# A change to a kernel

A Trainium2 kernel in raw Bass. Each change is traced through the code before it is run; then its result is given, and at the end why.

## The inputs

From the reference program:

~~~python
D_MODEL = 1024
BATCH = 1
SEQ = 128
DEPTH = 2
DEC_BATCH = 1
DEC_SEQ = 512
PAST_LEN = 128
GRID_W = 64
HEAD_DIM = 64
MLA_HEADS = 6
MLA_Q_LORA = 256
MLA_KV_LORA = 128
MLA_NOPE = 64
MLA_ROPE = 32
MLA_V = 64
NA_HEADS = 4
NA_WIN_ROWS = 8
NA_WIN_COLS = 16
GQA_HEADS = 6
GQA_KV_HEADS = 2
MIX_W = MLA_HEADS * MLA_V + NA_HEADS * HEAD_DIM + GQA_HEADS * HEAD_DIM
D_FF = -(-8 * D_MODEL // (3 * 256)) * 256
ROPE_THETA = 10000.0
Q_BLOCK = 128
EPS = 1e-6
NEG_INF = -1e30
OFF_CKV = MLA_Q_LORA
OFF_KROPE = OFF_CKV + MLA_KV_LORA
OFF_NA = OFF_KROPE + MLA_ROPE
OFF_GQA = OFF_NA + 3 * NA_HEADS * HEAD_DIM
OFF_GK = OFF_GQA + GQA_HEADS * HEAD_DIM
OFF_GV = OFF_GK + GQA_KV_HEADS * HEAD_DIM
IN_COLS = OFF_GV + GQA_KV_HEADS * HEAD_DIM
kernel_name = 'hybrid_mla_natten_gqa_diffusion_step'
~~~

The reference program's inputs, by name, type and shape:

~~~text
x_prompt: float32 [1, 128, 1024]
x_sample: float32 [1, 512, 1024]
cache_mla_ckv: float32 [1, 2, 128, 128]
cache_mla_krope: float32 [1, 2, 128, 32]
cache_na_k: float32 [1, 2, 128, 4, 64]
cache_na_v: float32 [1, 2, 128, 4, 64]
cache_gqa_k: float32 [1, 2, 128, 2, 64]
cache_gqa_v: float32 [1, 2, 128, 2, 64]
c: float32 [1, 1024]
c_ctx: float32 [1024]
w_ada: float32 [2, 1024, 6144]
b_ada: float32 [2, 6144]
norm_mix_g: float32 [2, 1024]
norm_ffn_g: float32 [2, 1024]
w_in: float32 [2, 1024, 1824]
mla_q_norm_g: float32 [2, 256]
mla_kv_norm_g: float32 [2, 128]
w_q_up: float32 [2, 256, 576]
w_kv_up: float32 [2, 128, 768]
na_rpb: float32 [2, 4, 15, 31]
gqa_q_norm_g: float32 [2, 64]
gqa_k_norm_g: float32 [2, 64]
w_out: float32 [2, 1024, 1024]
w_gate: float32 [2, 1024, 2816]
w_up: float32 [2, 1024, 2816]
w_down: float32 [2, 2816, 1024]
final_norm_g: float32 [1024]
~~~

## The kernel

This version passes the check below. Parts that the changes do not touch are left out, as marked.

~~~python
from contextlib import ExitStack
import concourse.bass as bass
from concourse import mybir
F32 = mybir.dt.float32
F32R = mybir.dt.float32r
ALU = mybir.AluOpType
ACT = mybir.ActivationFunctionType
AX = mybir.AxisListType
P = 128
DM = 1024
KD = DM // P
LAT, CTX, T = 512, 128, 640
HALF = T // 2
NT = T // P
# ... lines 15 to 17 left out
OFF_CKV, OFF_KR, OFF_NA = 256, 384, 416
NA_Q, NA_K, NA_V = OFF_NA, OFF_NA + 256, OFF_NA + 512
OFF_G = OFF_NA + 768
G_K = OFF_G + 384
G_V = OFF_G + 512
# ... lines 23 to 27 left out
NADA = 48
# ... lines 29 to 34 left out
KEYS = 768
WIN = 713
MLA_SCALE = 96.0 ** -0.5
HD_SCALE = 0.125
HEADS = [("na", h) for h in range(4)] + [("mla", h) for h in range(6)] + [("gqa", h) for h in range(6)]
PAIR_TILE = [3, 4, 0, 1, 2, 5, 6, 7]
NH = len(HEADS)
NP = NH // 2
UNITS = 5 * NH
TS = 5 * NH + NP
NA_M = [(0, 1), (0, 2), (1, 3), (2, 3)]
NA_OFF = [0, 256, 640, 1024]
NA_COLS = 1280
def na_range(m):
    if m == 4:
# ... lines 50 to 60 stand in the diff
def prep_steps(g):
    kind, h = HEADS[g]
    if kind == "mla":
        s = [("Qa", g), ("Qb", g), ("Ka", g), ("Kb", g)]
        if h < 2:
            s.append(("Kpe", g))
        return s
    return [("Ka", g), ("Qa", g), ("Qb", g)] if key_slot(g)[1] else [("Qa", g), ("Qb", g)]
def schedule():
    def prep(g):
        steps = [("BM", g)] if g < NH and HEADS[g][0] == "na" else []
        if g < NH:
# ... lines 73 to 78 left out
    def spread(steps, first, count, leave=()):
        places = [i for i in range(2 * count) if i not in leave]
        for n, st in enumerate(steps):
            extra[2 * first + places[n * len(places) // len(steps)]].append(st)
    for g in range(NH):
# ... lines 84 to 87 left out
    spread([("GZ", t) for t in range(NT)], 25, 18)
    order = [("BM", 0)]
    trans = []
    for g in range(NH):
        trans += [("T", g, m) for m in range(5)]
    for n in range(slots):
        if n < 5 * NH:
            order.append(("S", n // 5, n % 5))
# ... lines 96 to 111 stand in the diff
HEAD0 = [("M",) + s for s in prep_steps(0)]
MISC = [s[1:] for s in HEAD0 + SCHED if s[0] == "M"]
# ... lines 114 to 119 stand in the diff
    return HEADS[2 * pair][0]
def v_at(pair):
    return pair if pair < 2 else pair - 3
def last_t_of(g):
    return T_AT[("T", g, 4)]
def build(nc, a, out):
    ctx = ExitStack()
    with ctx:
        def sem(name):
            return ctx.enter_context(nc.semaphore(name))
        def sb(name, shape, dt=F32, scope=ctx):
            return scope.enter_context(nc.sbuf_tensor(name, shape, dt))
# ... lines 132 to 137 stand in the diff
        coef = sb("coef", [P, 2, KD, 2])
        rstd = sb("rstd", [P, T])
        b_ada = sb("b_ada", [P, DEPTH, NADA])
        norm_g = sb("norm_g", [P, DEPTH, 2, KD])
        fin_g = sb("fin_g", [P, KD])
        qn_g = sb("qn_g", [P, DEPTH, 2])
        kv_g = sb("kv_g", [P, P])
        g8 = sb("g8", [P, 512])
        rope = sb("rope", [P, 4, 2, 96])
        mask = sb("mask", [P, NA_COLS // ROWS])
        ident = sb("ident", [P, P])
        ones = sb("ones", [P, P])
        stat = sb("stat", [P, NT, 10])
# ... lines 151 to 157 left out
        rsum = sb("rsum", [P, UNITS])
        rinv = sb("rinv", [P, UNITS])
# ... lines 160 to 207 left out
        V = sb("V", [P, 2, 2, 6, 192], F32R)
        K = sb("K", [P, 2, 2, KEYS], F32R)
        Q = sb("Q", [P, 2, 2, T], F32R)
        pT = sb("pT", [P, 2, 2, 512], F32R)
        probs = sb("probs", [P, 2, 4, T])
        probs_p = sb("probs_p", [P, 4, P])
        ztmp = sb("ztmp", [P, 512])
        wkv_raw = sb("wkv_raw", [P, KEYS])
        ps = ctx.enter_context(nc.psum_tensor("ps", [P, 8, 512], F32))
# ... lines 217 to 246 left out
        cstat = sem("cstat")
        cstat_ms = sem("cstat_ms")
        cstat_rms = sem("cstat_rms")
# ... lines 250 to 258 left out
        g_norm = sem("g_norm")
        g_roped = sem("g_roped")
        kv_out = sem("kv_out")
# ... lines 262 to 268 left out
        kc_hi = sem("kc_hi")
        v_hi = sem("v_hi")
        v_ready = sem("v_ready")
        s_ready = sem("s_ready")
        biased = sem("biased")
# ... lines 274 to 282 stand in the diff
        pv_done = sem("pv_done")
        o_hi = sem("o_hi")
        o_ready = sem("o_ready")
        wo_in = [sem(f"wo_in{i}") for i in range(2)]
        wo_hi = sem("wo_hi")
# ... lines 288 to 294 left out
        up_ready = sem("up_ready")
        dw_hi = sem("dw_hi")
        dw_ready = sem("dw_ready")
        gu_ps = sem("gu_ps")
        sl_ready = sem("sl_ready")
# ... lines 300 to 306 stand in the diff
        y_ready = sem("y_ready")
        passed_pe = sem("passed_pe")
        passed_sc = sem("passed_sc")
        passed_po = sem("passed_po")
        y_out = sem("y_out")
        XD = KD + FB * KD
        def settled(eng, passed):
            eng.sem_inc(passed, 1)
        block = ctx.enter_context(nc.Block())
        def v_slots(pair, q, t0, n):
            v = V[:, pair % 2, q, t0:t0 + n, :]
            return bass.AP(tensor=v.tensor, offset=v.offset, ap=[list(v.ap[0]), [192, n], [128, 2], [1, 64]])
        def v_sources(g, q):
            kind, h = HEADS[g]
            pair = g // 2
            res = []
            for slot in range(2):
                c0 = NA_V + 64 * (h + slot) if kind == "na" else G_V + 64 * ((h + slot) // 3)
                cc = 64 * (h + slot) if kind == "na" else 64 * ((h + slot) // 3)
                cache = vc_na if kind == "na" else vc_g
                d0 = 128 * slot
                res.append((V[:, pair % 2, q, 0:NT, d0:d0 + 64], z[:, 0:NT, c0:c0 + 64], V[:, pair % 2, 0, 0:NT, d0:d0 + 64]))
                res.append((V[:, pair % 2, q, 5, d0:d0 + 64], cache[:, cc:cc + 64], V[:, pair % 2, 0, 5, d0:d0 + 64]))
            return res
# ... lines 331 to 334 left out
        def ada_slot(l, t):
            ring, n = ring_of(l, t)
            slot = n % ring
            if slot < 2:
                where = ada_w[:, slot]
            elif l:
                where = ada_wf[:, slot - 2]
            elif slot < RING2:
                where = ada_wq[:, slot - 2]
            else:
                where = ada_w1[:, slot - RING2]
            return where, ada_in[slot], 16 * (len(slot_users(l, t)) + 1), l * NADA + t
        def slot_users(l, t):
            slot = ring_of(l, t)[1] % ring_of(l, t)[0]
            tiles = [(m, u) for m in range(l + 1) for u in range(t if m == l else NADA)]
            return [(m, u) for m, u in tiles if ring_of(m, u)[1] % ring_of(m, u)[0] == slot]
        def pT_at(n, q, c0, c1):
# ... lines 352 to 382 stand in the diff
                dst, arrived, _, _ = ada_slot(l, t)
                before = slot_users(l, t)
                if before:
                    m, u = before[-1]
                    sp.wait_ge(dots, 2 * (m * NADA + u + 1))
                sp.dma_start(dst, a["w_adaT"][l, t * P:(t + 1) * P, :]).then_inc(arrived, 16)
# ... lines 389 to 393 left out
            for l in range(DEPTH):
                if l == 0:
                    sp.dma_start(silu_c[:], a["cond"].unsqueeze(0).broadcast_to([P, 2, DM])).then_inc(cond_in, 16)
# ... lines 397 to 407 left out
                sp.dma_start(g8[:], a["g8"][l:l + 1, :].to_broadcast([P, 512])).then_inc(small_in, 16)
# ... lines 409 to 438 left out
                for o in range(KD):
# ... lines 440 to 443 left out
                    if o == 1:
                        sp.wait_ge(o_ready, l * 2 * NP + 2 * NP)
# ... lines 446 to 448 left out
                        if l + 1 < DEPTH:
                            sp.dma_start(silu_f[:], a["cond"].unsqueeze(0).broadcast_to([P, 2, DM])).then_inc(cond_in, 16)
# ... lines 451 to 471 left out
        def _(pe):
            def split_mm(dst, lh, ll, rh, rl, start, stop):
                pe.matmul(dst, lh, rh, start=start, stop=False, skip_group_check=True)
                pe.matmul(dst, lh, rl, start=False, stop=False, skip_group_check=True)
                return pe.matmul(dst, ll, rh, start=False, stop=stop, skip_group_check=True)
            def sum_squares(n):
                pe.wait_ge(acc_ready, n * (KD - 1))
                for j in range(2):
# ... lines 480 to 485 stand in the diff
                pe.wait_ge(done, l * per_layer + n)
            def misc_step(l, what, g):
                kind, h = HEADS[g]
                take7(l)
                settled(pe, passed_pe)
                if what in ("Qa", "Qb"):
                    if kind == "mla" and g == 4 and what == "Qa":
                        pe.wait_ge(q_roped, 8 * l + 8)
                    if kind == "gqa" and what == "Qa" and h == 0:
                        pe.wait_ge(g_roped, l * 4 + 4)
                        settled(pe, passed_pe)
                if what == "Qa" or (what == "Ka" and kind != "mla") or what == "Qb":
                    ts_ = range(4) if what != "Qb" else [4]
                    for t in ts_:
# ... lines 500 to 504 left out
                        else:
# ... lines 506 to 508 left out
                            if kind == "gqa" and what == "Ka" and h == 0 and t == 0:
                                pe.wait_ge(g_roped, l * 4 + 4)
                                pe.wait_ge(g_norm, l * NT + NT)
# ... lines 512 to 515 left out
                elif what in ("Ka", "Kb"):
                    c0, c1 = (0, LAT) if what == "Ka" else (LAT, KEYS)
# ... lines 518 to 524 left out
                else:
                    tiles = [0, 1, 2, 3] if what == "Va" else [4, 5]
                    for n, t in enumerate(tiles):
                        k0 = {4: 640, 5: LAT}.get(t, t * P)
                        src = [wkv[:, q, h * P:(h + 2) * P].rearrange("p (a b) -> p a b", a=2)[:, :, 64:P] for q in range(2)]
# ... lines 530 to 534 left out
            for l in range(DEPTH):
# ... lines 536 to 589 left out
                for s in SCHED:
                    if s[0] == "S":
# ... lines 592 to 596 left out
                        if u >= 2:
                            pe.wait_ge(exp_done, l * UNITS + u - 1)
# ... lines 599 to 608 left out
                        for n, (bank, c0, w, k0) in enumerate(parts):
                            dst = ps[:, bank, c0:c0 + w]
                            first = c0 == 0
                            if kind == "mla":
                                m = split_mm(dst, Q[0:96, gb, 0, qs], Q[0:96, gb, 1, qs], K[0:96, kb, 0, k0:k0 + w],
                                             K[0:96, kb, 1, k0:k0 + w], first, True)
                            else:
                                pe.matmul(dst, Q[:, gb, 0, qs], K[:, kb, 0, k0:k0 + w], start=first, stop=False,
                                          skip_group_check=True)
                                m = pe.matmul(dst, Q[:, gb, 0, qs], K[:, kb, 1, k0:k0 + w], start=False, stop=True,
                                              skip_group_check=True)
                        m.then_inc(s_ready, 1)
                    elif s[0] == "T":
                        _, g, mt = s
# ... lines 623 to 633 stand in the diff
                                m0, m1 = NA_M[i]
# ... lines 635 to 641 stand in the diff
                            pair, slot = g // 2, g % 2
                            if slot == 0 and mt == 0:
                                if kind_of_pair(pair) == "mla":
                                    pe.wait_ge(misc_done, l * NM + MISC_AT[("Vb", 2 * pair)] + 1)
                                else:
                                    pe.wait_ge(v_ready, l * NV + v_at(pair) + 1)
                                if pair > 0:
                                    pe.wait_ge(o_ready, l * 2 * NP + 2 * pair - 1)
                            pe.wait_ge(pT_ready, l * TS + n + 1)
                            vt = 5 if mt == 4 else mt
                            c0, c1 = a0 * P, (a1 + 1) * P
                            lh, ll = (V[:, pair % 2, q, vt, 64 * slot:64 * slot + P] for q in range(2))
                            m = split_mm(ps[:, 6, c0:c1], lh, ll, pT_at(n, 0, c0, c1), pT_at(n, 1, c0, c1),
# ... lines 655 to 667 stand in the diff
                            pe.wait_ge(pT_ready, l * TS + n + 1)
                            take7(l)
                            for slot in range(2):
                                lh, ll = (V[:, pair % 2, q, 4, 64 * slot:64 * slot + P] for q in range(2))
                                c0, c1 = slot * P, (slot + 1) * P
                                m = split_mm(ps[:, 7, 0:P], lh, ll, pT_at(n, 0, c0, c1), pT_at(n, 1, c0, c1),
                                             slot == 0, slot == 1)
                            m.then_inc(pv_done, 1)
                            prev7[0] = (o_ready, 2 * NP, 2 * pair + 2)
                        pending.append(pvp)
                    elif s[0] == "OP":
                        flush(1 if T_AT[("TP", s[1])] + 1 < TS else 0)
                    elif s[0] == "M":
                        misc_step(l, *s[1:])
                pe.wait_ge(o_ready, l * 2 * NP + 2 * NP)
# ... lines 683 to 739 left out
        def _(sc):
# ... lines 741 to 768 left out
            def misc_hi_part(l, what, g):
# ... lines 770 to 773 left out
                hi = 96 if kind == "mla" else 64
                scale = MLA_SCALE if kind == "mla" else HD_SCALE
# ... lines 776 to 791 left out
                else:
                    pair = g // 2
# ... lines 794 to 796 left out
                    dst = v_slots(pair, 0, t0, n)
                    i = sc.activation(dst, ps[:, 7, 0:n * P].rearrange("p (t a b) -> p t a b", t=n, a=2), ACT.Copy)
                i.then_inc(misc_hi, 1)
            def exponentials(l, u):
# ... lines 801 to 806 left out
                if i == 4:
                    if g >= 4:
                        sc.wait_ge(pT_ps, l * TS + T_AT[("TP", g // 2 - 2)] + 1)
                    src, dst = ps[:, bk, 0:P], probs_p[:, g % 4, :]
                elif kind == "na":
                    w = (NA_M[i][1] - NA_M[i][0] + 2) * P
                    src, dst = ps[:, bk, 0:w], probs[:, g % 2, i, 0:w]
                else:
                    src = ps[:, bk:bk + 2, 0:HALF]
                    dst = probs[:, g % 2, i, :].rearrange("p (a b) -> p a b", a=2)
# ... lines 817 to 822 left out
            for l in range(DEPTH):
# ... lines 824 to 842 left out
                for c in range(IC):
# ... lines 844 to 852 left out
                    if c == 5:
                        sc.wait_ge(z_done, l * IC * NT + 2 * NT)
                        for t in range(NT):
                            sc.activation(rstd[:, 0:256], z[:, t, 0:256], ACT.Square, accum_out=stat[:, t, 0:1]).then_inc(act_own, 1)
# ... lines 857 to 861 left out
                        sc.activation(stat[:, :, 0:2], stat[:, :, 0:2], ACT.Sqrt).then_inc(cstat_rms, 1)
# ... lines 863 to 866 left out
                for e in range(4):
# ... lines 868 to 871 left out
                    if e < 2:
                        sc.activation(cqT[:, e, 0, 0:LAT], ps[:, e, :], ACT.Copy, scale=qn_g[:, l, e:e + 1]).then_inc(cT_hi, 1)
                    elif e == 2:
                        sc.activation(ckvT[:, 0, 0:LAT], ps[:, e, :], ACT.Copy).then_inc(cT_hi, 1)
                    else:
                        for q in range(2):
                            sc.activation(cqT[:, q, 0, LAT:T], ps[:, 3, q * P:(q + 1) * P], ACT.Copy, scale=qn_g[:, l, q:q + 1])
                        sc.activation(ckvT[:, 0, 640:KEYS], ps[:, 3, 2 * P:3 * P], ACT.Copy).then_inc(cT_hi, 1)
                misc_hi_part(l, "Qb", 0)
                for n in range(2 * NT):
                    t, j = n // 2, n % 2
                    sc.wait_ge(qm_ps, l * 2 * NT + n + 1)
                    sc.activation(qm[:, t, j * 288:(j + 1) * 288], ps[:, 4 + n % 3, 0:288], ACT.Copy).then_inc(qm_done, 1)
# ... lines 885 to 887 left out
                for s in SCHED:
                    if s[0] == "S":
                        for u in in_flight(S_AT[s], 1):
                            exponentials(l, u)
                    elif s[0] in ("T", "TP"):
                        n = T_AT[s]
                        if s[0] == "TP":
                            c0, c1 = 0, 2 * P
                        else:
# ... lines 897 to 913 stand in the diff
                        misc_hi_part(l, *s[1:])
                    elif s[0] == "WK":
                        sc.wait_ge(wkv_in, 16 * l + 16)
                        settled(sc, passed_sc)
                        sc.activation(wkv[:, 0], wkv_raw[:], ACT.Copy).then_inc(wqk_hi, 1)
                        sc.activation(ckvT[:, 0, LAT:640], kc_mla[:], ACT.Copy).then_inc(wqk_hi, 1)
                    elif s[0] == "GS":
# ... lines 921 to 923 left out
                        sc.activation(ztmp[:], z[:, t, OFF_G:G_V], ACT.Square).then_inc(gsq, 1)
                    elif s[0] == "GR":
                        sc.wait_ge(cstat_ms, 2 * l + 2)
                        sc.activation(stat[:, :, 2:10], stat[:, :, 2:10], ACT.Sqrt).then_inc(cstat_rms, 1)
                    elif s[0] == "V":
                        g = s[1]
                        pair = g // 2
                        if pair >= 2:
                            sc.wait_ge(pv_done, l * TS + T_AT[("TP", pair - 2)] + 1)
                        for dst, src, _ in v_sources(g, 0):
                            i = sc.activation(dst, src, ACT.Copy)
                        i.then_inc(v_hi, 1)
                for o in range(KD):
# ... lines 937 to 939 left out
                    sc.activation(wo[:, o % 2, 0], wo_raw[:, o % 2], ACT.Copy).then_inc(wo_hi, 1)
                    if o >= 3:
                        square(l, l * XD + 2, o - 3)
                def gw_split(b):
                    sc.wait_ge(gw_in, 32 * (l * FB + b) + 32)
                    for w in range(2):
                        sc.activation(gw[:, w, 0], gw_raw[:, w], ACT.Copy).then_inc(gw_hi, 1)
# ... lines 947 to 978 left out
        def _(ve):
            def f(t):
                return t.bitcast(F32)
            def lo(dst, src, hi):
                return ve.tensor_tensor(dst, src, f(hi), ALU.subtract)
# ... lines 984 to 1036 left out
            def residual(l, y, o, banks, part):
                ve.wait_ge(y_ps, y)
                for hf_, c0, c1, q in ((0, 0, HALF, 0), (1, HALF, LAT, 0), (1, LAT, T, 1)):
                    s0 = c0 - hf_ * HALF
# ... lines 1041 to 1044 left out
            def cached_keys(l, g):
                kind, h = HEADS[g]
                gb, (kb, new_keys) = g % 2, key_slot(g)
                if kind == "na":
                    n, src, r = g, kc_na[0:64, h, :], slice(0, 64)
                elif kind == "gqa" and new_keys:
                    n, src, r = 6 + kb, kc_g[0:64, h // 3, :], slice(0, 64)
                elif kind == "mla" and h < 2:
                    n, src, r = g, kc_pe[64:96, :], slice(64, 96)
# ... lines 1054 to 1059 left out
            def misc_lo_part(l, what, g):
# ... lines 1061 to 1063 left out
                if what in ("Qa", "Qb"):
                    c0, c1 = (0, LAT) if what == "Qa" else (LAT, T)
                    if kind == "mla":
                        r, dst, scale = slice(0, 96), Q[0:96, gb, 1, c0:c1], MLA_SCALE
                    else:
                        r, dst, scale = slice(0, 64), Q[64:P, gb, 0, c0:c1], HD_SCALE
# ... lines 1070 to 1082 left out
                else:
                    pair = g // 2
                    t0, n = (0, 4) if what == "Va" else (4, 2)
                    src = ps[:, 7, 0:n * P].rearrange("p (t a b) -> p t a b", t=n, a=2)
# ... lines 1087 to 1090 left out
            for l in range(DEPTH):
# ... lines 1092 to 1124 left out
                for t in range(NT):
                    ve.tensor_scalar(z[:, t, 0:256], z[:, t, 0:256], stat[:, t, 0:1], None, ALU.mult)
                    ve.scalar_tensor_tensor(out=z[:, t, OFF_CKV:OFF_KR], in0=z[:, t, OFF_CKV:OFF_KR],
                                            scalar=stat[:, t, 1:2], in1=kv_g[:], op0=ALU.mult, op1=ALU.mult).then_inc(c_norm, 1)
# ... lines 1129 to 1133 left out
                for e in range(4):
# ... lines 1135 to 1137 left out
                    if e < 2:
                        ve.scalar_tensor_tensor(out=cqT[:, e, 1, 0:LAT], in0=ps[:, e, :], scalar=qn_g[:, l, e:e + 1],
                                                in1=f(cqT[:, e, 0, 0:LAT]), op0=ALU.mult, op1=ALU.subtract).then_inc(cT_ready, 1)
                    elif e == 2:
                        lo(ckvT[:, 1, 0:LAT], ps[:, e, :], ckvT[:, 0, 0:LAT]).then_inc(cT_ready, 1)
                    else:
# ... lines 1144 to 1147 left out
                        lo(ckvT[:, 1, 640:KEYS], ps[:, 3, 2 * P:3 * P], ckvT[:, 0, 640:KEYS]).then_inc(cT_ready, 1)
# ... lines 1149 to 1151 left out
                for s in SCHED:
                    if s[0] == "S":
# ... lines 1154 to 1157 left out
                        ve.wait_ge(s_ready, l * UNITS + u + 1)
                        if i == 4:
                            src = ps[:, bk, 0:P]
                        elif kind == "na":
                            w = (NA_M[i][1] - NA_M[i][0] + 1) * P
                            if i == 0:
                                ve.wait_ge(bias_ready, l * 4 + g + 1)
                            ve.tensor_tensor(ps[:, bk, 0:w], ps[:, bk, 0:w], bias_h[:, g % 2, NA_OFF[i]:NA_OFF[i] + w],
                                             ALU.add).then_inc(biased, 1)
                            ve.wait_ge(biased, l * 16 + 4 * g + i + 1)
                            src = ps[:, bk, 0:w + P]
                        else:
# ... lines 1170 to 1176 stand in the diff
                            c0, c1 = 0, 2 * P
                        else:
# ... lines 1179 to 1185 stand in the diff
                        ve.wait_ge(o_hi, l * 2 * NP + 2 * s[1] + part + 1)
                        lo(hT[:, o, 1, c0:c1], ps[:, bank, 0:c1 - c0], hT[:, o, 0, c0:c1]).then_inc(o_ready, 1)
                    elif s[0] == "C":
                        cached_keys(l, s[1])
                    elif s[0] == "M":
                        misc_lo_part(l, *s[1:])
                    elif s[0] == "WK":
                        ve.wait_ge(wqk_hi, 3 * l + 3)
                        lo(wkv[:, 1], wkv_raw[:], wkv[:, 0])
                        lo(ckvT[:, 1, LAT:640], kc_mla[:], ckvT[:, 0, LAT:640]).then_inc(wkv_ready, 1)
                    elif s[0] == "GS":
                        t = s[1]
                        ve.wait_ge(gsq, l * NT + t + 1)
                        ve.tensor_reduce(stat[:, t, 2:10], ztmp[:].rearrange("p (h d) -> p h d", h=8), AX.X, ALU.add).then_inc(gstat, 1)
# ... lines 1200 to 1221 stand in the diff
                    if o >= 1:
                        residual(l, l * XD + o, o - 1, 2 + 2 * ((o - 1) % 3), 2)
                    if o >= 4:
                        add_square(l, 2 * l + 1, o - 3)
                def gate_lo(b):
                    ve.wait_ge(gw_hi, 2 * (l * FB + b) + 1)
                    lo(gw[:, 0, 1], gw_raw[:, 0], gw[:, 0, 0]).then_inc(gate_ready, 1)
                def up_lo(b):
                    ve.wait_ge(gw_hi, 2 * (l * FB + b) + 2)
                    lo(gw[:, 1, 1], gw_raw[:, 1], gw[:, 1, 0]).then_inc(up_ready, 1)
                def down_lo(b):
                    ve.wait_ge(dw_hi, l * FB + b + 1)
                    lo(dw[:, 1], dw_raw[:], dw[:, 0]).then_inc(dw_ready, 1)
# ... lines 1235 to 1244 left out
                def ffn_block(b, last):
                    base = (l * FB + b) * 4
                    def gated(j, hf_):
# ... lines 1248 to 1250 left out
                        ve.tensor_tensor(mm[:, hf_], sl[:, hf_], ps[:, 4 * j + 2 + hf_, 0:HALF], ALU.mult).then_inc(mm_ready, 1)
                    def act_lo(j, hf_):
                        ve.wait_ge(act_hi, base + 2 * j + hf_ + 1)
                        cols = slice(hf_ * HALF, (hf_ + 1) * HALF)
                        lo(act[:, j, 1, cols], mm[:, hf_], act[:, j, 0, cols]).then_inc(act_ready, 1)
# ... lines 1256 to 1288 left out
        def _(po):
# ... lines 1290 to 1303 left out
            def modulated(base, n):
                po.wait_ge(rstd_ready, n)
                for k in range(KD):
                    if k >= 2:
                        po.wait_ge(hf_ready, base + k - 1)
                        po.wait_ge(h_hi, base + k - 1)
                    po.tensor_tensor(tn[:, k % 2], x[:, k], rstd[:], ALU.mult).then_inc(tn_ready, 1)
            def window(l, h):
                v = a["rpb"][l, h, :]
                src = bass.AP(tensor=v.tensor, offset=v.offset, ap=[[15, 16], [1, 8], [1, WIN]])
                po.dma_start(win[:, 0:WIN], src).then_inc(win_in, 16)
            for l in range(DEPTH):
                modulated(l * 2 * KD, 2 * l + 1)
                po.wait_ge(z_done, l * IC * NT + IC * NT)
                window(l, 0)
                po.wait_ge(wi_ready, l * IC + IC)
# ... lines 1320 to 1324 left out
                for s in SCHED:
                    if s[0] == "BM":
                        h = s[1]
                        po.wait_ge(win_in, 16 * (4 * l + h + 1))
                        if h >= 2:
                            po.wait_ge(max_ready, l * UNITS + 5 * (h - 1))
                        for n in range(4):
# ... lines 1332 to 1335 left out
                            src = bass.AP(tensor=w.tensor, offset=w.offset + WIN - 1 - 15 * kc0,
                                          ap=[list(w.ap[0]), [-15, cols], [-1, ROWS]])
                            c0 = NA_OFF[n]
                            i = po.tensor_tensor(bias_h[:, h % 2, c0:c0 + cols * ROWS].rearrange("p (c r) -> p c r", r=ROWS), src,
                                                 mask[:, c0 // ROWS:c0 // ROWS + cols].unsqueeze(2).broadcast_to([P, cols, ROWS]),
                                                 ALU.add)
                        i.then_inc(bias_ready, 1)
                        if h + 1 < 4:
                            po.wait_ge(bias_ready, l * 4 + h + 1)
                            window(l, h + 1)
# ... lines 1346 to 1351 stand in the diff
                        if turned:
                            po.wait_ge(q_roped, l * 8 + turned)
                        if s[0] == "KR":
# ... lines 1355 to 1369 stand in the diff
                        if t:
                            po.wait_ge(g_roped, l * 4 + t)
                        rotate(l * OWN + 24 + 3 * t, 8, 64, view, rope[:, t, 0, 0:64], rope[:, t, 1, 0:64], tmp).then_inc(g_roped, 1)
                        po.wait_ge(g_roped, l * 4 + t + 1)
                modulated(l * 2 * KD + KD, 2 * l + 2)
def constants():
    import numpy as np
    t = np.arange(LAT)
# ... lines 1378 to 1396 left out
    return rope, mask, np.eye(P, dtype=np.float32)
def kernel(**inputs):
# ... lines 1399 to 1402 left out
    rope, mask, ident = constants()
# ... lines 1404 to 1407 left out
    arrays = {
# ... lines 1409 to 1415 left out
        "g8": np.concatenate([np.tile(g["gqa_q_norm_g"], (1, 6)), np.tile(g["gqa_k_norm_g"], (1, 2))], 1),
# ... lines 1417 to 1441 left out
~~~

## The check

Each version is built for the chip and then run in the instruction-level simulator with its race detector on. The run must end, and the outputs must be finite and agree with the reference within bounds. A version can fail by a data race, a semaphore race, a deadlock, NaN or inf, wrong values, a read of memory that it has not written, or a refusal by the build. The simulator fills memory that was never written with NaN and refuses most reads of bytes that still belong to an earlier tile.

## Change 1, to the kernel above

~~~diff
--- before.py
+++ after.py
@@ -50,11 +50,6 @@
         return 0, 3
     ns = [n for n in range(4) if NA_M[n][0] <= m <= NA_M[n][1]]
     return ns[0], ns[-1]
-def normaliser(g):
-    na = HEADS[g][0] == "na"
-    return {"pool": (0, 4) if na else (0, 1, 4), "act": (1, 2) if na else (2,), "dve": (3,)}
-def normalised(engine, g):
-    return sum(len(normaliser(h)[engine]) for h in range(g))
 def key_slot(g):
     kind, h = HEADS[g]
     return (h // 3, h % 3 == 0) if kind == "gqa" else (g % 2, True)
@@ -96,16 +91,16 @@
         k = n - 6
         prompt = k >= 10 and k % 10 == 0
         if prompt:
-            order += [("TP", k // 10 - 1), ("OL", k // 10 - 1)]
+            order.append(("TP", k // 10 - 1))
+        if n >= 12 and n % 10 == 2:
+            order.append(("RI", n // 10 - 1))
         order += extra[2 * n]
         if 0 <= k < len(trans):
             order.append(trans[k])
+        if n >= 14 and n % 10 == 4:
+            order.append(("RB", n // 10 - 1))
         if prompt:
-            order.append(("OP", k // 10 - 1))
-        for i in (1, 2):
-            g = (n - i - 3) // 5
-            if n >= i + 3 and (n - i - 3) % 5 == 0 and g < NH and i in normaliser(g)["act"]:
-                order.append(("N", g, i))
+            order += [("OS", k // 10 - 1), ("OL", k // 10 - 1), ("OP", k // 10 - 1)]
         order += extra[2 * n + 1]
     return order
 SCHED = schedule()
@@ -114,6 +109,8 @@
 MISC_AT = {s: n for n, s in enumerate(MISC)}
 NM = len(MISC)
 T_AT = {s: n for n, s in enumerate([s for s in SCHED if s[0] in ("T", "TP")])}
+TURNS = [s for s in SCHED if s[0] in ("T", "TP", "RB")]
+TURN_AT = {s: n for n, s in enumerate(TURNS)}
 S_AT = {s: n for n, s in enumerate([s for s in SCHED if s[0] == "S"])}
 NV = 5
 def kind_of_pair(pair):
@@ -132,6 +129,8 @@
         x = sb("x", [P, KD, T])
         s0 = ExitStack()
         pT3 = sb("pT3", [P, 2, 512], F32R, s0)
+        rwide = sb("rwide", [P, 5, P], F32, s0)
+        rope_t = sb("rope_t", [P, 6 * 32], F32, s0)
         s0.close()
         ada_w = sb("ada_w", [P, 2, DM])
         mod = sb("mod", [P, DEPTH, NADA, 2])
@@ -274,9 +273,10 @@
         max_ready = sem("max_ready")
         exp_done = sem("exp_done")
         rinv_ready = sem("rinv_ready")
-        p_ready = sem("p_ready")
-        p2_ready = sem("p2_ready")
-        p3_ready = sem("p3_ready")
+        rwide_ready = sem("rwide_ready")
+        rb_ready = sem("rb_ready")
+        rT_ready = sem("rT_ready")
+        o_scaled = sem("o_scaled")
         pT_ps = sem("pT_ps")
         pT_hi = sem("pT_hi")
         pT_ready = sem("pT_ready")
@@ -300,7 +300,7 @@
         mm_ready = sem("mm_ready")
         act_hi = sem("act_hi")
         act_ready = sem("act_ready")
-        dve_own = sem("dve_own")
+        gz_scaled = sem("gz_scaled")
         dots = sem("dots")
         pool_own = sem("pool_own")
         act_own = sem("act_own")
@@ -352,31 +352,16 @@
             return pT3[:, q, c0:c1] if n % 3 == 2 else pT[:, n % 3, q, c0:c1]
         def in_flight(u, lag):
             return ([u - lag] if u >= lag else []) + (list(range(UNITS - lag, UNITS)) if u == UNITS - 1 else [])
-        def reciprocals(ve, l, u):
-            for w in in_flight(u, 2):
-                ve.wait_ge(exp_done, l * UNITS + w + 1)
-                ve.reciprocal(rinv[:, w:w + 1], rsum[:, w:w + 1]).then_inc(rinv_ready, 1)
-                norm_unit(ve, "dve", l, w)
-        def norm_unit(eng, who, l, u):
-            g, i = u // 5, u % 5
-            if i not in normaliser(g)[who]:
-                return
-            kind = HEADS[g][0]
-            if i == 4:
-                t = probs_p[:, g % 4, :]
-            elif kind == "na":
-                t = probs[:, g % 2, i, 0:(NA_M[i][1] - NA_M[i][0] + 2) * P]
-            else:
-                t = probs[:, g % 2, i, :]
-            eng.wait_ge(rinv_ready, l * UNITS + u + 1)
-            if who == "act":
-                settled(eng, passed_sc)
-                eng.activation(t, t, ACT.Copy, scale=rinv[:, u:u + 1]).then_inc(p2_ready, 1)
-            elif who == "dve":
-                eng.tensor_scalar(t, t, rinv[:, u:u + 1], None, ALU.mult).then_inc(p3_ready, 1)
-            else:
-                settled(eng, passed_po)
-                eng.tensor_scalar(t, t, rinv[:, u:u + 1], None, ALU.mult).then_inc(p_ready, 1)
+        def bank_of(step):
+            return 4 + TURN_AT[step] % 2
+        def turned_away(l, step):
+            n = TURN_AT[step] - 2
+            if n < 0:
+                return None
+            prev = TURNS[n]
+            if prev[0] == "RB":
+                return rT_ready, l * NP + prev[1] + 1
+            return pT_ready, l * TS + T_AT[prev] + 1
         @block.sync
         def _(sp):
             def ada_load(l, t):
@@ -480,6 +465,9 @@
                     m = pe.matmul(ps[:, j, 0:HALF], ones[:], rstd[:, j * HALF:(j + 1) * HALF],
                                   start=True, stop=True, skip_group_check=True)
                 m.then_inc(ss_done, 1)
+            def take_bank(l, step):
+                if turned_away(l, step):
+                    pe.wait_ge(*turned_away(l, step))
             prev7 = [None]
             def take7(l):
                 done, per_layer, n = prev7[0]
@@ -623,11 +611,8 @@
                         kind = HEADS[g][0]
                         n = T_AT[s]
                         if mt == 0:
-                            pe.wait_ge(p_ready, l * normalised("pool", NH) + normalised("pool", g + 1) - 1)
-                            pe.wait_ge(p2_ready, l * normalised("act", NH) + normalised("act", g + 1))
-                            pe.wait_ge(p3_ready, l * NH + g + 1)
-                        if n >= 2:
-                            pe.wait_ge(pT_ready, l * TS + n - 1)
+                            pe.wait_ge(exp_done, l * UNITS + 5 * g + 4)
+                        take_bank(l, s)
                         a0, a1 = na_range(mt) if kind == "na" else (0, 3)
                         for i in range(a0, a1 + 1):
                             if kind == "na":
@@ -635,7 +620,7 @@
                                 pos = (m1 - m0 + 1 if mt == 4 else mt - m0) * P
                             else:
                                 pos = mt * P
-                            m = pe.transpose(ps[:, 4 + n % 2, i * P:(i + 1) * P], probs[:, g % 2, i, pos:pos + P], ident[:])
+                            m = pe.transpose(ps[:, bank_of(s), i * P:(i + 1) * P], probs[:, g % 2, i, pos:pos + P], ident[:])
                         m.then_inc(pT_ps, 1)
                         flush(1)
                         def pv(g=g, mt=mt, n=n, a0=a0, a1=a1):
@@ -655,13 +640,23 @@
                                          slot == 0 and mt == 0, False)
                             m.then_inc(pv_done, 1)
                         pending.append(pv)
+                    elif s[0] == "RB":
+                        pair = s[1]
+                        pe.wait_ge(rwide_ready, l * NP + pair + 1)
+                        take_bank(l, s)
+                        for i in range(4):
+                            m = pe.matmul(ps[:, bank_of(s), i * P:(i + 1) * P], rwide[:, i], ident[:], start=True, stop=True,
+                                          skip_group_check=True)
+                        m.then_inc(rb_ready, 1)
                     elif s[0] == "TP":
                         pair = s[1]
                         n = T_AT[s]
-                        pe.wait_ge(p_ready, l * normalised("pool", NH) + normalised("pool", 2 * pair + 2))
-                        pe.wait_ge(pT_ready, l * TS + n - 1)
+                        pe.wait_ge(exp_done, l * UNITS + 10 * pair + 10)
+                        take_bank(l, s)
+                        pe.matmul(ps[:, bank_of(s), 2 * P:3 * P], rwide[:, 4], ident[:], start=True, stop=True,
+                                  skip_group_check=True)
                         for slot in range(2):
-                            m = pe.transpose(ps[:, 4 + n % 2, slot * P:(slot + 1) * P], probs_p[:, (2 * pair + slot) % 4, :], ident[:])
+                            m = pe.transpose(ps[:, bank_of(s), slot * P:(slot + 1) * P], probs_p[:, (2 * pair + slot) % 4, :], ident[:])
                         m.then_inc(pT_ps, 1)
                         flush(1)
                         def pvp(pair=pair, n=n):
@@ -897,17 +892,21 @@
                             a0, a1 = na_range(s[2]) if HEADS[s[1]][0] == "na" else (0, 3)
                             c0, c1 = a0 * P, (a1 + 1) * P
                         sc.wait_ge(pT_ps, l * TS + n + 1)
+                        if s[0] == "TP":
+                            sc.activation(rstd[:, LAT:T], ps[:, bank_of(s), 2 * P:3 * P], ACT.Copy)
                         if n >= 3:
                             sc.wait_ge(pv_done, l * TS + n - 2)
-                        sc.activation(pT_at(n, 0, c0, c1), ps[:, 4 + n % 2, c0:c1], ACT.Copy).then_inc(pT_hi, 1)
+                        sc.activation(pT_at(n, 0, c0, c1), ps[:, bank_of(s), c0:c1], ACT.Copy).then_inc(pT_hi, 1)
+                    elif s[0] == "RB":
+                        sc.wait_ge(rb_ready, l * NP + s[1] + 1)
+                        sc.wait_ge(o_scaled, l * 2 * NP + 2 * s[1])
+                        sc.activation(rstd[:, 0:LAT], ps[:, bank_of(s), :], ACT.Copy).then_inc(rT_ready, 1)
                     elif s[0] == "OL":
-                        sc.wait_ge(pv_done, l * TS + T_AT[("TP", s[1])])
+                        sc.wait_ge(o_scaled, l * 2 * NP + 2 * s[1] + 1)
                         sc.activation(hT[:, PAIR_TILE[s[1]], 0, 0:LAT], ps[:, 6, :], ACT.Copy).then_inc(o_hi, 1)
                     elif s[0] == "OP":
-                        sc.wait_ge(pv_done, l * TS + T_AT[("TP", s[1])] + 1)
+                        sc.wait_ge(o_scaled, l * 2 * NP + 2 * s[1] + 2)
                         sc.activation(hT[:, PAIR_TILE[s[1]], 0, LAT:T], ps[:, 7, 0:P], ACT.Copy).then_inc(o_hi, 1)
-                    elif s[0] == "N":
-                        norm_unit(sc, "act", l, 5 * s[1] + s[2])
                     elif s[0] == "C":
                         cached_keys(l, s[1])
                     elif s[0] == "M":
@@ -1170,7 +1169,6 @@
                             src = ps[:, bk:bk + 2, 0:HALF]
                         ve.tensor_reduce(negmax[:, u:u + 1], src, AX.XY if len(src.shape) == 3 else AX.X, ALU.max,
                                          negate=True).then_inc(max_ready, 1)
-                        reciprocals(ve, l, u)
                     elif s[0] in ("T", "TP"):
                         n = T_AT[s]
                         if s[0] == "TP":
@@ -1179,7 +1177,16 @@
                             a0, a1 = na_range(s[2]) if HEADS[s[1]][0] == "na" else (0, 3)
                             c0, c1 = a0 * P, (a1 + 1) * P
                         ve.wait_ge(pT_hi, l * TS + n + 1)
-                        lo(pT_at(n, 1, c0, c1), ps[:, 4 + n % 2, c0:c1], pT_at(n, 0, c0, c1)).then_inc(pT_ready, 1)
+                        lo(pT_at(n, 1, c0, c1), ps[:, bank_of(s), c0:c1], pT_at(n, 0, c0, c1)).then_inc(pT_ready, 1)
+                    elif s[0] == "RI":
+                        ve.wait_ge(exp_done, l * UNITS + 10 * s[1] + 10)
+                        ve.reciprocal(rinv[:, 10 * s[1]:10 * s[1] + 10], rsum[:, 10 * s[1]:10 * s[1] + 10]).then_inc(rinv_ready, 1)
+                    elif s[0] == "OS":
+                        ve.wait_ge(pv_done, l * TS + T_AT[("TP", s[1])])
+                        ve.wait_ge(rT_ready, l * NP + s[1] + 1)
+                        ve.tensor_tensor(ps[:, 6, :], ps[:, 6, :], rstd[:, 0:LAT], ALU.mult).then_inc(o_scaled, 1)
+                        ve.wait_ge(pv_done, l * TS + T_AT[("TP", s[1])] + 1)
+                        ve.tensor_tensor(ps[:, 7, 0:P], ps[:, 7, 0:P], rstd[:, LAT:T], ALU.mult).then_inc(o_scaled, 1)
                     elif s[0] in ("OL", "OP"):
                         o = PAIR_TILE[s[1]]
                         part, bank, c0, c1 = (0, 6, 0, LAT) if s[0] == "OL" else (1, 7, LAT, T)
@@ -1200,22 +1207,9 @@
                     elif s[0] == "GR":
                         ve.wait_ge(gstat, l * NT + NT)
                         ve.tensor_scalar(stat[:, :, 2:10], stat[:, :, 2:10], 1.0 / 64, EPS, ALU.mult, ALU.add).then_inc(cstat_ms, 1)
-                    elif s[0] == "V":
-                        g = s[1]
-                        ve.wait_ge(v_hi, l * NV + v_at(g // 2) + 1)
-                        for dst, src, hi in v_sources(g, 1):
-                            i = lo(dst, src, hi)
-                        i.then_inc(v_ready, 1)
-                    elif s[0] == "GZ":
-                        t = s[1]
-                        zg = z[:, t, OFF_G:G_V].rearrange("p (h d) -> p h d", h=8)
-                        if t == 0:
-                            ve.wait_ge(cstat_rms, 2 * l + 2)
-                            ve.reciprocal(stat[:, :, 2:10], stat[:, :, 2:10]).then_inc(cstat, 1)
-                            ve.wait_ge(cstat, 2 * l + 2)
-                        ve.tensor_tensor(zg, zg, stat[:, t, 2:10].unsqueeze(2).broadcast_to([P, 8, 64]), ALU.mult).then_inc(dve_own, 1)
-                        ve.wait_ge(dve_own, l * NT + t + 1)
-                        ve.tensor_tensor(z[:, t, OFF_G:G_V], z[:, t, OFF_G:G_V], g8[:], ALU.mult).then_inc(g_norm, 1)
+                    elif s[0] == "GZ" and s[1] == 0:
+                        ve.wait_ge(cstat_rms, 2 * l + 2)
+                        ve.reciprocal(stat[:, :, 2:10], stat[:, :, 2:10]).then_inc(cstat, 1)
                 for o in range(KD):
                     ve.wait_ge(wo_hi, l * KD + o + 1)
                     lo(wo[:, o % 2, 1], wo_raw[:, o % 2], wo[:, o % 2, 0]).then_inc(wo_ready, 1)
@@ -1346,6 +1340,8 @@
                     elif s[0] in ("KR", "QR"):
                         t = s[1]
                         if t == 0 and s[0] == "KR":
+                            if l == 0:
+                                po.wait_ge(dots, 2 * NADA)
                             po.wait_ge(kv_out, l * 64 + 64)
                         if t == 0 and s[0] == "QR":
                             po.wait_ge(qm_done, l * 2 * NT + 2 * NT)
@@ -1355,15 +1351,32 @@
                             n, view = 1, z[:, t, OFF_KR:OFF_NA].unsqueeze(1)
                         else:
                             n, view = 6, qm[:, t, :].rearrange("p (h d) -> p h d", h=6)[:, :, 64:96]
-                        tmp = rstd[:, 0:32 * n].rearrange("p (h d) -> p h d", h=n)
+                        tmp = rope_t[:, 0:32 * n].rearrange("p (h d) -> p h d", h=n)
                         rotate(l * OWN + 3 * turned, n, 32, view, rope[:, t, 0, 64:96], rope[:, t, 1, 64:96],
                                tmp).then_inc(q_roped, 1)
                         turned += 1
-                    elif s[0] == "S":
-                        for u in in_flight(S_AT[s], 2):
-                            norm_unit(po, "pool", l, u)
-                    elif s[0] == "GZ" and s[1] < 4:
+                    elif s[0] == "V":
+                        g = s[1]
+                        po.wait_ge(v_hi, l * NV + v_at(g // 2) + 1)
+                        for dst, src, hi in v_sources(g, 1):
+                            i = po.tensor_tensor(dst, src, hi.bitcast(F32), ALU.subtract)
+                        i.then_inc(v_ready, 1)
+                    elif s[0] == "RI":
+                        pair = s[1]
+                        po.wait_ge(rinv_ready, l * NP + pair + 1)
+                        po.wait_ge(o_scaled, l * 2 * NP + 2 * pair)
+                        of_heads = rinv[:, 10 * pair:10 * pair + 10].rearrange("p (h i) -> p i h", h=2)
+                        po.tensor_copy(rwide[:].rearrange("p i (h d) -> p i h d", h=2),
+                                       of_heads.unsqueeze(3).broadcast_to([P, 5, 2, 64])).then_inc(rwide_ready, 1)
+                    elif s[0] == "GZ":
                         t = s[1]
+                        zg = z[:, t, OFF_G:G_V].rearrange("p (h d) -> p h d", h=8)
+                        po.wait_ge(cstat, 2 * l + 2)
+                        po.tensor_tensor(zg, zg, stat[:, t, 2:10].unsqueeze(2).broadcast_to([P, 8, 64]), ALU.mult).then_inc(gz_scaled, 1)
+                        po.wait_ge(gz_scaled, l * NT + t + 1)
+                        po.tensor_tensor(z[:, t, OFF_G:G_V], z[:, t, OFF_G:G_V], g8[:], ALU.mult).then_inc(g_norm, 1)
+                        if t == 4:
+                            continue
                         po.wait_ge(g_norm, l * NT + t + 1)
                         view = z[:, t, OFF_G:G_V].rearrange("p (h d) -> p h d", h=8)
                         tmp = ztmp[:].rearrange("p (h d) -> p h d", h=8)
~~~

### Trace

1. Hunks in order.
- `normaliser`/`normalised` go.
- `schedule`: `OL` moves after the turn; `RI`, `RB`, `OS` are added; `N` goes.
- `TURNS`/`TURN_AT` number T, TP and RB.
- `rwide` (2560 B) and `rope_t` (768 B) join `pT3` in scope `s0`.
- Semaphores: `p_ready`, `p2_ready`, `p3_ready`, `dve_own` out; `rwide_ready`, `rb_ready`, `rT_ready`, `o_scaled`, `gz_scaled` in.
- `bank_of`, `turned_away` and `take_bank` choose and guard banks 4/5.
- PE: T/TP wait on `exp_done`; RB and a matmul in TP spread 1/sum.
- Scalar: copies the factors to `rstd`; OL/OP wait on `o_scaled`.
- Vector: per-pair reciprocal; OS scales banks 6 and 7; V and most of GZ leave.
- Pool: `rope_t` as tmp, V low parts, `rwide`, the GZ multiplies; normalising leaves.

2. Schedule by hand, k=n-6. RI 0 at n=12, RB 0 at n=14 after T8, TP 0 at n=16, then T10, OS 0, OL 0, OP 0. Pair p: RI at 10p+12, RB at 10p+14, TP and OS at 10p+16. Pair 7: RI 82, RB 84, TP 86, with no T after it. `slots` is not printed, but TP 7 already needed n=86, and an eighth RI would need n=92.

3. Space. `pT3` is 4096 B, so `s0` holds 4096+2560+768=7424 B. `ada_w` is 2·1024·4=8192 B and is allocated right after the close. If freed space is reused in order, as `pT3` needs, the new names lie under `ada_w` slot 1. Only one net semaphore is added.

4. Could overlaid bytes still be in use? In layer 0 the first KR waits `po.wait_ge(dots, 2 * NADA)`, 96, all layer-0 tiles. RI 0 follows `rinv_ready` from Vector at n=12, later than the T2 write of `pT3` at n=8. Layer-1 loads follow the printed `o_ready` wait at `o == 1`, as far as shown; that value comes after the last pv, hence after `rwide` and rope are finished.

5. Layer 1 has no explicit `dots` wait at KR. Does Pool outrun the last layer-1 dot product? KR waits `kv_out` at 128; its producers and the place of the layer-1 dot products are left out. The name `ada_wf` and the `silu_f` load during output projection point to layer 0's tail. No printed line shows a fault; this remains a risk.

6. Banks. Turns 0..8 are T0..T8, 9 is RB 0, 10 is T9, 11 is TP 0, 12 is T10. RB 0 (bank 5) waits turn 7, `pT_ready`≥8. T9 waits turn 8. TP 0 (bank 5) waits turn 9: `rT_ready`≥1, given when Scalar finished reading. T10 waits turn 10, T9. Scalar and Vector use the same `bank_of`. Scalar's extra TP read precedes its `pT_hi` copy on a strict FIFO queue, and Vector reads only after `pT_hi`. No two engines share a bank unordered.

7. Flags. RB's four matmuls all start in one bank. The Trainium skill's PSUM page says a start clears bits, not data, so separate columns without later accumulation are sound. TP's columns 256:384 precede transposes to 0:256; nothing accumulates there.

8. Values. `rwide[:, i]` as stationary with identity gives out[m, q]=rwide[q, i, m]. `of_heads` maps unit 10p+5h+i to (i, h), repeated over 64. PV puts slot 0 in partitions 0:64 and slot 1 in 64:128, since V has its gap at 64:128. Columns are queries i·128+q. Tile 4 goes to `rstd[:, LAT:T]` for bank 7. The factor matches each output; dividing after PV is algebraically equal, with unnormalised weights at most 1.

9. `rwide` reuse: RI p waits `o_scaled`≥2p. The second increment of pair p-1 follows its `pv_done` for TP, which follows both PE reads. `rwide` is filled completely before RB, which waits `rwide_ready` p+1. The copy has three free dims within SBUF and is legal for Pool.

10. `rstd` reuse: Scalar waits `o_scaled`≥2p before RB's write; the TP write comes later on the same queue. Rope has moved off `rstd` to `rope_t`, 192 values, exactly 6·32. Vector's OS waits `rT_ready`, and its second wait on `pv_done` comes after TP's `pT_ready`, hence after the copy of 512:640. The layer-start modulation reads precede `z_done`, so they are over.

11. OS against PE. Is bank 6 stable? `pv_done`≥T_AT[TP 0]=10 covers all ten pvs of the pair. T10 flushes T9's pv; T10's own pv stays pending and later waits `o_ready`≥1, after OL. Bank 7: `pvp` sets `prev7` to `o_ready` 2p+2, so the next user waits. Vector's low part reads banks 6/7 after `o_hi`, which Scalar gives only after `o_scaled`; that orders Vector's read-after-write.

12. Deadlock? Vector at OS 0 needs T9's pv (PE at T10) and `pvp` (PE at OP 0, `flush(1)`). PE reaches OP 0 without needing anything after OS 0: TP's and T10's banks are released earlier, and `take7` refers to an earlier bank-7 user. For pair 7, `flush(0)` runs both pending items. Scalar's RB p needs OS p-1, eight slots earlier. RI 7 at n=82 needs `exp_done` 80, finished by the `in_flight` tail at u=79. No cycle appears.

13. Removed normalisation waits. T g mt=0 now waits `exp_done` 5g+4, covering units 5g..5g+3, the only ones in `probs`. TP waits 10p+10, covering both `probs_p`. Reuse of `probs_p` waits for TP of pair-2; the guard for `probs` is left out but unchanged.

14. GZ on Pool. Vector's reciprocal raises `cstat` to 2l+2, on which Pool waits; the first multiply increments `gz_scaled` and is waited for. This orders the second multiply after the first one's write of the same bytes. `g_norm` is still 5 per layer; t=4 leaves by `continue`, with no rotation, as `s[1] < 4` did.

15. V on Pool. The wait on `v_hi` carries Scalar's `pv_done` guard for pairs ≥2, and the last increment feeds PE's `v_ready`. Are earlier Pool writes covered by one increment? Each core handles its instructions in order and completion joins all eight, so the last completion implies the earlier ones. Operands are in SBUF and `hi` is viewed as F32. Bytes 64:128 are untouched.

16. Forecast: every new handshake closes on printed lines. The riskiest new access is Pool's `rwide`/`rope_t` over `ada_w`, closed by `dots` in layer 0 and `rinv_ready` for `rwide`, with layer 1 resting on unseen ordering. Next is the in-place scaling of bank 6, closed by `pv_done` before it and `o_ready` after it. A pass is expected; a race in the overlay is the main alternative.

Verdict before the run: it passes the check (chance of passing: 77 in 100).

### Result

The version passed the check. It also gave the right result on a Trainium2 chip.

## Why change 1 passed

A near version failed with a data race:

~~~text
RaceCondition: Single-core race (core 0)
WRITE(rope_t) without proper synchronization with prior op READ(ada_w) which is DVE instruction #131, but this WRITE is only synchronized with DVE instructions through #127.
[cut]
~~~

From that version to this one (the hunks that bear on the fault; 9 others are left out):

~~~diff
--- before.py
+++ after.py
@@ -1336,4 +1341,6 @@
                         t = s[1]
                         if t == 0 and s[0] == "KR":
+                            if l == 0:
+                                po.wait_ge(dots, 2 * NADA)
                             po.wait_ge(kv_out, l * 64 + 64)
                         if t == 0 and s[0] == "QR":
~~~

The weakest place is the overlay. `pT3` takes 4096 B, then `rwide` 2560 B and `rope_t` 768 B, 7424 B in all, inside the 8192 B of `ada_w` allocated after `s0.close()`; `rope_t` falls at bytes 6656 to 7423, in slot 1. Pool writes it first in the `KR` rotation, while Vector may still be reading layer 0's `ada_w` tiles.

The line that orders this is `po.wait_ge(dots, 2 * NADA)` under `if l == 0`. `ada_load` counts two `dots` per tile, so 96 means all 48 layer-0 tiles are consumed. The near version had only `kv_out` there, and its message fits: WRITE(rope_t) against READ(ada_w) by DVE #131, ordered only through #127. The message gives no source line; the KR rotation is the likely writer. The deciding rule, no write over aliased bytes before the reader has finished, comes from the message; the skill pages add that engines are ordered only by semaphores.

`rwide` needs no such wait: `rinv_ready` comes from a Vector reciprocal much later on Vector's strict FIFO queue. For layer 1 the printed `o_ready` wait stands in the output projection, but the refill of `ada_w`, the `kv_out` producers and the place of the layer-1 dots are left out. The simulator pass covers that order, and the chip gave the right result; the near version on a chip is not run.

The trace in hindsight. Steps 3 and 4 decided it: step 3 put `rope_t` under `ada_w`, and step 4 closed layer 0 with `po.wait_ge(dots, 2 * NADA)`, 96, the line the near version lacked. Two side remarks are misstated, neither of them bearing on the verdict: in step 2 the `RI` that would need n=92 is the ninth (RI 8), since pairs 0 to 7 already make eight, and in step 15 the untouched part of `V` is columns 64:128, not bytes 64:128. Recounted: 7424 of 8192 B; turns 9, 10, 11 and 12 for RB 0, T9, TP 0 and T10; `pT_ready` 8 for RB 0; ten pvs before OS 0. Step 5 rested on left-out lines for layer 1 and step 11 on the unprinted body of `flush`; step 13 took the `probs` guard as given. The result settles the layer-1 overlay order as the checker sees it, and step 12's absence of deadlock.

To carry over. When a new scratch buffer is laid over a buffer from an earlier phase, find the first write to it on its engine and check for a wait that covers every read of the old buffer by the other engine, by counting those reads or through a later compute instruction of that engine, not merely some later-looking semaphore.
